# A change to a kernel

A Trainium2 kernel in raw Bass. Each change is traced through the code before it is run; then its result is given, and at the end why.

## The inputs

From the reference program:

~~~python
D_MODEL = 2048
BATCH = 1
SEQ = 256
DEPTH = 1
DEC_BATCH = 8
DEC_SEQ = 1
PAST_LEN = 1024
PAGE_SIZE = 128
N_HEADS = 8
HEAD_DIM = 64
V_DIM = 2 * HEAD_DIM
ATTN_QK = N_HEADS * 2 * HEAD_DIM
ATTN_WIDTH = N_HEADS * V_DIM
D_CONV = 1024
CONV_WIDTH = 3
D_FF = 5632
ROPE_THETA = 500000.0
ROT_DIM = HEAD_DIM // 4
Q_BLOCK = 128
LN_EPS = 1e-5
NEG_INF = -1e30
DEEPNORM_ALPHA = (2.0 * DEPTH) ** 0.25
DEEPNORM_BETA = (8.0 * DEPTH) ** -0.25
SPLIT_SIZES = (ATTN_QK, ATTN_QK, ATTN_WIDTH, D_CONV, D_CONV, D_CONV, D_MODEL, D_MODEL)
SPLIT_OFFSETS = [int(o) for o in np.cumsum(SPLIT_SIZES)[:-1]]
D_IN = int(sum(SPLIT_SIZES))
kernel_name = 'hybrid_diffattn_shortconv_macaron_deepnorm_step'
_drawn_inputs = setup_inputs
def setup_inputs(seed: int = 0) -> dict:
    key = jax.random.key(seed)
    ks = jax.random.split(key, 24)
    n_pages = PAST_LEN // PAGE_SIZE
    n_used = DEC_BATCH * n_pages
    n_pool = n_used + (n_used + 3) // 4
    def nrm(k, shape, scale):
        return jax.random.normal(k, shape, jnp.float32) * scale
    return {
        'x_prompt': nrm(ks[0], (BATCH, SEQ, D_MODEL), 1.0),
        'x_sample': nrm(ks[1], (DEC_BATCH, DEC_SEQ, D_MODEL), 1.0),
        'cache_k': nrm(ks[2], (DEPTH, n_pool, PAGE_SIZE, N_HEADS, V_DIM), 1.0),
        'cache_v': nrm(ks[3], (DEPTH, n_pool, PAGE_SIZE, N_HEADS, V_DIM), 1.0),
        'state_conv': nrm(ks[4], (DEPTH, DEC_BATCH, CONV_WIDTH - 1, D_CONV), 1.0),
        'page_table': jax.random.permutation(ks[5], n_pool)[:n_used].reshape(DEC_BATCH, n_pages).astype(jnp.int32),
        'ln_g': 1.0 + nrm(ks[6], (DEPTH, 3, D_MODEL), 0.02),
        'ln_b': nrm(ks[7], (DEPTH, 3, D_MODEL), 0.02),
        'ffn1_w_gate': nrm(ks[8], (DEPTH, D_MODEL, D_FF), D_MODEL ** -0.5),
        'ffn1_w_up': nrm(ks[9], (DEPTH, D_MODEL, D_FF), D_MODEL ** -0.5),
        'ffn1_w_down': nrm(ks[10], (DEPTH, D_FF, D_MODEL), D_FF ** -0.5 * DEEPNORM_BETA),
        'w_in': nrm(ks[11], (DEPTH, D_MODEL, D_IN), D_MODEL ** -0.5),
        'conv_w': nrm(ks[12], (DEPTH, CONV_WIDTH, D_CONV), CONV_WIDTH ** -0.5),
        'lambda_q1': nrm(ks[13], (DEPTH, HEAD_DIM), 0.1),
        'lambda_k1': nrm(ks[14], (DEPTH, HEAD_DIM), 0.1),
        'lambda_q2': nrm(ks[15], (DEPTH, HEAD_DIM), 0.1),
        'lambda_k2': nrm(ks[16], (DEPTH, HEAD_DIM), 0.1),
        'subln_g': 1.0 + nrm(ks[17], (DEPTH, V_DIM), 0.02),
        'w_attn_out': nrm(ks[18], (DEPTH, ATTN_WIDTH, D_MODEL), ATTN_WIDTH ** -0.5 * DEEPNORM_BETA),
        'w_conv_out': nrm(ks[19], (DEPTH, D_CONV, D_MODEL), D_CONV ** -0.5 * DEEPNORM_BETA),
        'w_o': nrm(ks[20], (DEPTH, D_MODEL, D_MODEL), D_MODEL ** -0.5 * DEEPNORM_BETA),
        'ffn2_w_gate': nrm(ks[21], (DEPTH, D_MODEL, D_FF), D_MODEL ** -0.5),
        'ffn2_w_up': nrm(ks[22], (DEPTH, D_MODEL, D_FF), D_MODEL ** -0.5),
        'ffn2_w_down': nrm(ks[23], (DEPTH, D_FF, D_MODEL), D_FF ** -0.5 * DEEPNORM_BETA),
    }
def setup_inputs(seed=0):
    import zlib
    import numpy as np
    out = dict(_drawn_inputs(seed))
    spreads = {}
    factors = {'lambda_q1': 7.841, 'lambda_k1': 8.0, 'lambda_q2': 7.725, 'lambda_k2': 8.0, 'subln_g': 8.0}
    for name, (base, spread) in spreads.items():
        noise = np.random.default_rng([zlib.crc32(name.encode()), seed]).standard_normal(out[name].shape)
        drawn = base * np.exp(spread * noise) if base else spread * noise
        out[name] = __import__('jax').numpy.asarray(drawn.astype(out[name].dtype))
    for name, factor in factors.items():
        out[name] = (out[name] * factor).astype(out[name].dtype)
    return out
~~~

## The kernel

This version passes the check below. Parts that the changes do not touch are left out, as marked.

~~~python
import itertools
from contextlib import ExitStack, contextmanager
import numpy as np
import concourse.bass as bass
from concourse import mybir
ALU = mybir.AluOpType
ACT = mybir.ActivationFunctionType
F32 = mybir.dt.float32
F32R = mybir.dt.float32r
I32 = mybir.dt.int32
AX = mybir.AxisListType.X
P = 128
D = 2048
T = 256
B = 8
N = T + B
F = 5632
HEADS, HD, VD = 8, 64, 128
DC = 1024
PAGE, PAGES = 128, 8
DT, FT, AT = D // P, F // P, DC // P
KC, MC = 2, 4
RING = 4
LEAD = 3
WARM = 10
WC = MC * P
ALPHA = 2.0 ** 0.25
# ... lines 28 to 38 stand in the diff
ROT = 8
SLOTS = PAGES + 1
PT = 2
PAGE_SLOTS = 9
SEQS = 4
GROUPS = B // SEQS
HEAD_STATS = 22
LATE = DT - MC
# ... lines 47 to 52 left out
    def add(self, by=1):
# ... lines 54 to 80 left out
def program(nc, a, out):
    with ExitStack() as ctx:
        def sem(name):
            return ctx.enter_context(nc.semaphore(name))
# ... lines 85 to 94 left out
        TILE = N * 4
# ... lines 96 to 99 left out
        y_norm = at("y_norm", [P, DT, N], F32, x_at + DT * TILE)
# ... lines 101 to 103 left out
        ident = at("ident", [P, P])
        ones = at("ones", [P, P])
# ... lines 106 to 116 left out
        pick = at("pick", [P, GROUPS, HEADS, SEQS])
# ... lines 118 to 120 left out
        one_sum = at("one_sum", [P, N])
        sq_sum = at("sq_sum", [P, N])
# ... lines 123 to 125 left out
        mean_sq = at("mean_sq", [P, N])
        rstd = at("rstd", [P, N])
        two_sum = at("two_sum", [P, KC, N], F32, mean_at)
        eps = at("eps", [P, 2])
# ... lines 130 to 154 left out
        s_sums = at("s_sums", [P, DC], F32, area)
# ... lines 156 to 161 left out
        o_all = z_q
# ... lines 163 to 200 left out
        o_new = at("o_new", [P, HEADS, B], F32, ln_at + 1536)
# ... lines 202 to 209 left out
        ps = ctx.enter_context(nc.psum_tensor("ps", [P, 8, 512], F32))
# ... lines 211 to 226 left out
        out_of = [sem("out_of_banks0"), sem("out_of_banks1")]
# ... lines 228 to 231 left out
        dve_step = sem("dve_step")
# ... lines 233 to 236 left out
        ln_first_sum = sem("ln_first_sum")
        ln_shifted = sem("ln_shifted")
        ln_squared = sem("ln_squared")
        ln_partial = sem("ln_partial")
# ... lines 241 to 246 stand in the diff
        ln_scaled = sem("ln_scaled")
        ln_out = sem("ln_out")
        y_from_act = sem("y_from_act")
        y_from_dve = sem("y_from_dve")
        y_from_pool = sem("y_from_pool")
        ln_mean_copied = sem("ln_mean_copied")
# ... lines 253 to 306 left out
        seqs_out = sem("seqs_out")
# ... lines 308 to 321 left out
        q_scratch = nc.dram_tensor("q_scratch", [B, DC], F32, kind="Internal").ap()
        block = ctx.enter_context(nc.Block())
        K_CH, H_CH, A_CH = DT // KC, FT // KC, AT // KC
        FFN_PAIRS = F // WC
        OUT_PAIRS = D // WC // 2
        C_PAIRS = 3 * DC // (2 * WC)
        G_PAIRS = 2 * D // (2 * WC)
        CONSTS, MADE = 16 * 7, 13
        SHIFT_AFTER, SUMS_AFTER = 1, 1
        RAW_STEPS = DT + 2
        PAIRS_EARLY = PAIRS - 1
        PANELS = []
        for name, w, col, count, chunks in (
                ("k", "w_in", DC, 2, K_CH), ("v", "w_in", 2 * DC, 2, K_CH), ("c", "w_in", 3 * DC, 6, K_CH),
                ("conv_gate", "w_in", 6 * DC + D, 4, K_CH), ("conv_out", "w_conv_out", 0, 4, A_CH),
                ("attn_gate", "w_in", 6 * DC, 4, K_CH)):
            for i in range(count):
# ... lines 339 to 345 stand in the diff
        K_MULT = [9 + 3 * j // 2 if j < 50 else 84 + 19 * (j - 50) // 10 for j in range(PAGES_K)]
        SOFTMAX = [K_MULT[PAGES_K // 2 - 1] + 2, K_MULT[-1] + 2]
        SOFTMAX_BANKS = (7, 6), (4, 5)
        NEW_TOKEN = 12, 10
        V_STEP = 72, 78, 88, 94, 100, 107, 113, 120, 123, 127, 131, 134, 137, 140, 144, 147
        SUMS_OUT = [V_STEP[PAGES * (g + 1) - 1] for g in range(GROUPS)]
# ... lines 352 to 354 left out
        NORMED = (0, 1, 2), (3, 4), (5, 6, 7)
        NORM = [HEAD[heads[-1]] + VALUES + 5 for heads in NORMED]
# ... lines 357 to 372 left out
        def _(sp):
# ... lines 374 to 379 left out
            def x_pair(i):
                two = slice(KC * i, KC * (i + 1))
# ... lines 382 to 419 left out
            def pages(x):
                for i, (_, kind, n_) in enumerate(PAGE_ORDER):
# ... lines 422 to 429 left out
                    if i >= PAGE_SLOTS:
                        _, was, m = PAGE_ORDER[i - PAGE_SLOTS]
                        if was == "k":
                            sp.wait_ge(k_free, m + 1)
                        else:
                            sp.wait_ge(v_free, m // SEQS + 1)
# ... lines 436 to 451 left out
            for i in range(PAIRS - 2):
                two = slice(KC * i, KC * (i + 1))
                if KC * i in POOL_SHIFTS:
                    sp.wait_ge(y_from_pool, KC)
# ... lines 456 to 462 stand in the diff
            sp.wait_ge(conv_stored, 16 * 2)
        @block.gpsimd
        def _(pool):
            nc.gpsimd.memset(ones[:], 1.0).then_inc(made, 1)
            nc.gpsimd.memset(ident[:], 0.0).then_inc(made, 1)
            nc.gpsimd.memset(mask[:], 0.0).then_inc(made, 1)
            nc.gpsimd.memset(eps[:, 0:1], LN_EPS / ALPHA ** 2).then_inc(made, 1)
            nc.gpsimd.memset(eps[:, 1:2], LN_EPS).then_inc(made, 1)
            nc.gpsimd.memset(pick[:], 0.0).then_inc(made, 1)
            pool.wait_ge(made, 6)
            nc.gpsimd.affine_select(out=ident[:], in_=ident[:], compare_op=ALU.not_equal, fill=1.0, base=0,
# ... lines 474 to 477 left out
            for g in range(GROUPS):
                for part in range(2):
                    if part == 1:
                        pool.wait_ge(made, 10 + 2 * g)
                    nc.gpsimd.affine_select(out=pick[:, g], in_=pick[:, g], compare_op=ALU.not_equal, fill=1.0,
# ... lines 483 to 519 left out
            for i in POOL_CENTRES:
                two = y[:, KC * i:KC * (i + 1)]
# ... lines 522 to 528 left out
        def _(pe):
            n = Count()
            uses = [Count(), Count()]
# ... lines 532 to 543 left out
            def panel_chunk(banks, hi, lo, c, chunks, ready=None, first_bank=None, last_bank=None):
                pe.wait_ge(w_lo_ready, n.add() + RING)
                s = (n.n - 1) % RING
                if c == 0 and ready is not None:
                    for k in range(KC):
                        pe.wait_ge(*ready(k))
                        for m in range(MC):
                            if k == 0:
                                bank_free(banks, m, first_bank, last_bank)
                            mm = products(banks, s, m, k, hi, lo, k, False)
# ... lines 554 to 557 left out
                for m in range(MC):
                    if c == 0:
                        bank_free(banks, m, first_bank, last_bank)
                    for k in range(KC):
                        kt = c * KC + k
                        mm = products(banks, s, m, k, hi, lo, kt, kt == chunks * KC - 1)
# ... lines 564 to 574 left out
            def side_by_side(hi, lo, chunks, ready):
                for k in range(KC):
                    for s in range(2):
# ... lines 578 to 582 left out
                        for m in range(MC):
                            if k == 0:
                                bank_free(s, m, None, None)
                            mm = products(s, s, m, k, hi, lo, k, False)
# ... lines 587 to 591 left out
            def panel_by_tile(banks, hi, lo, chunks):
# ... lines 593 to 598 left out
                for m in range(MC):
                    for c, s in zip((chunks - 2, chunks - 1), slots):
                        for k in range(KC):
                            kt = c * KC + k
                            mm = products(banks, s, m, k, hi, lo, kt, kt == chunks * KC - 1)
# ... lines 604 to 616 left out
            def first_panels(k):
                for banks, c in itertools.product(range(2), range(K_CH)):
# ... lines 619 to 623 left out
                    for m in range(MC):
# ... lines 625 to 627 left out
                        for kk in range(KC):
# ... lines 629 to 633 left out
                            mm = nc.tensor.matmul(acc, wl, hi, start=False, stop=(kt == DT - 1))
                        if m == MC - 1:
                            mm.then_inc(w_used, 1)
                        elif c == K_CH - 1:
                            mm.then_inc(tile_done, 1)
                    if banks == 0 and c == SUMS_AFTER:
                        pe.wait_ge(ln_partial, 2 * k)
                        pe.wait_ge(out_of[1], uses[1](MC))
                        all_features(MC, one_sum[:], True, True).then_inc(ln_sums, 1)
                        all_features(MC + 1, sq_sum[:], True, True).then_inc(ln_sums, 1)
# ... lines 644 to 651 left out
                done = 1 + FFN_PAIRS * (k - 1)
                out_and_norm(norm, h_hi, h_lo, H_CH, ready=lambda kt: (h_ready, done + kt // MC + 1))
            def banks_free():
                for banks in range(2):
# ... lines 656 to 661 stand in the diff
                        pe.wait_ge(ln_first, k)
                        all_features(0, one_sum[:], True, True).then_inc(ln_first_sum, 1)
                panel(0, hi, lo, chunks, ready=ready)
                panel(1, hi, lo, chunks, after=first_tiles)
                panel(0, hi, lo, chunks, first_bank=(ln_shifted, 3 * k - 2))
                if k < NORMS:
                    panel(1, hi, lo, chunks)
                    return
# ... lines 670 to 681 stand in the diff
                                             z[:, t, j * P:(j + 1) * P], ident[:])
                mm.then_inc(turned, 1)
            def to_rows():
                nc.tensor.transpose(ps[0:ROWS, 4, 0:P], s_cols[:], ident[:]).then_inc(turned, 1)
            pe.sem_inc(w_used, RING)
            for banks in range(2):
                pe.sem_inc(out_of[banks], MC)
            pe.wait_ge(made, 1)
            for _ in range(WARM):
                nc.tensor.matmul(ps[:, 2 * MC - 1, 0:P], ones[:], ones[:], start=True, stop=True)
            ffn(1, 0, 1)
            first_panels(1)
            def prompt_scores(h):
# ... lines 695 to 699 left out
                if h > NORMED[0][-1]:
                    pe.wait_ge(o_turned, sum(h > heads[-1] for heads in NORMED))
                    pe.wait_ge(o_new_ready, sum(x + new < HEAD[h] for x, new in zip(SOFTMAX, NEW_TOKEN)))
                for c in range(2):
                    q, k = z_q[c * HD:(c + 1) * HD, h], z_k[c * HD:(c + 1) * HD, h]
                    nc.tensor.matmul(ps[:, 4 + c, 0:P], q[:, 0:P], k[:, 0:P], start=True, stop=True)
                    mm = nc.tensor.matmul(ps[:, 4 + c, P:3 * P], q[:, P:T], k[:, 0:T], start=True, stop=True)
                mm.then_inc(sc_done, 1)
            def turn_attention(h):
                pe.wait_ge(at_ready, h + 1)
                for b in range(3):
                    mm = nc.tensor.transpose(ps[:, 4, b * P:(b + 1) * P], attn[:, b], ident[:])
# ... lines 712 to 718 left out
            def turn_out(i):
                pe.wait_ge(o_normed, i + 1)
                for k in range(len(NORMED[i]) * PT):
                    mm = nc.tensor.transpose(ps[:, 4 + k // 4, (k % 4) * P:(k % 4 + 1) * P],
                                             o_tok[:, k // PT, k % PT], ident[:])
                mm.then_inc(o_kept, 1)
            def page_values(step):
# ... lines 726 to 731 left out
                for half in range(2):
                    for k in range(SEQS):
                        at_page = PAD * (1 - g) + (k * SLOTS + j) * 2 * HEADS
                        rows = slice(k * P // SEQS, (k + 1) * P // SEQS)
                        mm = nc.tensor.matmul(ps[rows, 6 + half], s_flat[:, at_page:at_page + P // SEQS].bitcast(F32),
# ... lines 737 to 739 left out
            def middle(x):
# ... lines 741 to 766 left out
                for g in range(GROUPS):
                    turn, sums = SOFTMAX_BANKS[g]
                    if x == SOFTMAX[g] - 1:
# ... lines 770 to 772 left out
                        nc.tensor.transpose(ps[0:64, turn, 0:P], s_max[:], ident[:]).then_inc(ss_turned, 1)
                    if x == SOFTMAX[g] + 1:
                        pe.wait_ge(ss_diag, g + 1)
                        nc.tensor.matmul(ps[:, turn, 0:64], ones[0:64], s_diag[:], start=True, stop=True).then_inc(ss_bcast, 1)
                    if x == SOFTMAX[g] + 7:
                        pe.wait_ge(ss_sums, g + 1)
                        nc.tensor.matmul(ps[:, sums, 0:64], ones[:], s_max[:], start=True, stop=True).then_inc(ss_den, 1)
                    if x == SOFTMAX[g] + NEW_TOKEN[g]:
                        pe.wait_ge(ss_attn, g + 1)
                        nc.tensor.matmul(ps[:, sums, 0:SEQS * HEADS], ones[:], s_attn(g)[:, :, PAGES], start=True, stop=True
# ... lines 783 to 788 left out
                        if step == PAGES:
                            pe.wait_ge(ss_split, 2)
                            pe.wait_ge(sums_kept, 1)
                        page_values(step)
# ... lines 793 to 800 stand in the diff
                    nc.tensor.matmul(ps[:, 7, 0:B * HEADS], ones[:], o_sqs[:], start=True, stop=True).then_inc(os_sumsq, 1)
            x = 0
            for name, i, _, _, chunks in PANELS:
                if name == "conv_out" and i == 0:
                    pe.wait_ge(yc_ready, 2)
                hi, lo = (yc_hi, yc_lo) if name == "conv_out" else (x_hi, x_lo)
                for c in range(chunks):
                    panel_chunk(0, hi, lo, c, chunks, ready=x_split(DT) if x < K_CH else None)
# ... lines 809 to 812 left out
            ffn(2, 2 * DT, 3)
        @block.scalar
        def _(sc):
# ... lines 816 to 835 left out
            def first_chunks():
                for k in range(KC):
                    for s in range(2):
# ... lines 839 to 845 left out
                        if s == 0:
                            sc.wait_ge(x_in_first if k == 0 else x_in[0], 16)
                            nc.scalar.activation(x_hi[:, k], y_norm[:, k], ACT.Copy
                                                 ).then_inc(x_hi_first if k == 0 else x_hi_ready, 1)
            def hi_pair(k, i):
                if k == 0:
                    two = slice(KC * i, KC * (i + 1))
                    sc.wait_ge(x_in[i], 16)
                    nc.scalar.activation(x_hi[:, two], y_norm[:, two], ACT.Copy).then_inc(x_hi_ready, 1)
                    return
                for t in range(KC * i, KC * (i + 1)):
                    sc.wait_ge(ln_scaled, (k - 1) * DT + t + 1)
# ... lines 858 to 864 stand in the diff
                    split_hi(2)
                    hi_pair(0, i)
                split_hi(3)
            def raw_tiles(k, tiles):
                for t in tiles:
                    nc.scalar.activation(raw[:, raw_slot(t, 0), 0:N], y[:, t], ACT.Copy,
                                         scale=ln_g[:, k - 1, t:t + 1]).then_inc(raw_hi_ready, 1)
            def first_panel_out(banks, func, dst):
                for m in range(MC):
                    sc.wait_ge(first_scaled, scaled.add())
                    nc.scalar.activation(dst[:, m], dst[:, m], func, bias=first_wg[:, banks, m, 1:2]).then_inc(first_out, 1)
# ... lines 876 to 879 left out
            def up_out(i, before, chunks):
                split_hi(before)
                at_.skip_panel(1, chunks)
                h_high(i, (out_of[1], out_n[1]()))
# ... lines 884 to 910 left out
            def out_and_norm(k, chunks):
# ... lines 912 to 932 left out
                for m in range(MC):
                    sc.wait_ge(out_of[1], out_n[1](m + 1 - MC))
                    square(slice(DT - MC + m, DT - MC + m + 1))
                if k < NORMS:
                    split_hi(1)
                    nc.scalar.activation(late_columns(0), late_gb(k), ACT.Copy).then_inc(raw_hi_ready, 1)
                    raw_tiles(k, range(LATE, DT))
                    split_hi(1)
                    sc.wait_ge(ln_mean, k)
                    nc.scalar.activation(mean_sq[:], mean[:], ACT.Square).then_inc(ln_mean_sq, 1)
                    split_hi(1)
                    sc.wait_ge(ln_var, k)
                    nc.scalar.activation(rstd[:], sq_sum[:], ACT.Sqrt, bias=eps[:, 0:1]).then_inc(ln_std, 1)
                    split_hi(1)
                    for i in range(PAIRS_EARLY):
                        hi_pair(k, i)
# ... lines 949 to 952 left out
                                first_panel_out(0, ACT.Identity, z_q)
                            else:
                                first_panel_out(0, ACT.Silu, first_gu[:, 0])
                            split_hi(1)
# ... lines 957 to 966 stand in the diff
                                         scale=ln_g[:, k - 1, t:t + 1]).then_inc(y_from_act, 1)
                two = slice(DT - 2 * KC, DT - KC)
                sc.wait_ge(y_from_act, len(ACT_SHIFTS))
                sc.wait_ge(y_from_dve, 1)
                sc.dma_start(out["y_t"].rearrange("(t p) n -> p t n", p=P)[:, two], y_norm[:, two]).then_inc(y_stored, 16)
            def tokens(dst, bank):
                k = tokens.n = tokens.n + 1
                sc.wait_ge(turned, k)
                nc.scalar.activation(dst, ps[:, bank:bank + 2].rearrange("p b n -> p (b n)"), ACT.Copy).then_inc(tok_ready, 1)
# ... lines 976 to 978 left out
                nc.scalar.activation(dst, ps[0:ROWS, 4, 0:P], ACT.Copy).then_inc(tok_ready, 1)
            tokens.n = 0
            for k in range(KC):
                sc.dma_start(y_norm[:, k], a["x_t"][:, k]).then_inc(x_in_first if k == 0 else x_in[0], 16)
# ... lines 983 to 988 stand in the diff
            def prompt_exp(h):
                sc.wait_ge(sc_max, h + 1)
                for part in range(2):
                    for c in range(2):
                        blocks = prob[:, c, 0:1] if part == 0 else prob[:, c, 1:3]
                        i = 2 * part + c
                        nc.scalar.activation(blocks, blocks, ACT.Exp, bias=stats[:, h, 4 + i:5 + i],
# ... lines 996 to 1000 left out
            def prompt_out(h):
                i = next(i for i, heads in enumerate(NORMED) if h in heads)
# ... lines 1003 to 1005 left out
                for part in range(2):
                    o = ps[:, 5, part * VD:(part + 1) * VD]
# ... lines 1008 to 1035 left out
            for x in range(LEAD, MIDDLE + LEAD):
# ... lines 1037 to 1105 left out
                for half in range(2):
                    if x == CONV + 20 + half:
                        sc.wait_ge(conv_done, half + 1)
                        four = slice(MC * half, MC * (half + 1))
                        nc.scalar.activation(yc_hi[:, four], conv_o[:, four], ACT.Copy).then_inc(conv_hi, 1)
                if x == SUMS_OUT[0] + LEAD + 1:
# ... lines 1112 to 1115 left out
                    nc.scalar.activation(s_sums[:], ps[:, 6:8].rearrange("p c n -> p (c n)"), ACT.Copy,
                                         scale=group_rows[:, 0:1]).then_inc(sums_kept, 1)
# ... lines 1118 to 1120 left out
                if x == BY_HEAD + 7:
                    sc.wait_ge(os_sumsq, 1)
                    nc.scalar.activation(o_sqs[:], ps[:, 7, 0:B * HEADS], ACT.Sqrt,
                                         bias=eps[:, 1:2], scale=1.0 / VD).then_inc(os_std, 1)
# ... lines 1125 to 1133 left out
            with loop(sc, OUT_PAIRS, *at_.steps(A_CH), (panels_m, 2)) as i:
                for banks in range(2):
# ... lines 1136 to 1138 left out
                    four = bass.ds(i * 8 + MC * banks, MC)
# ... lines 1140 to 1144 left out
        def _(v):
# ... lines 1146 to 1150 left out
            def then(ins):
                ins.then_inc(dve_step, 1)
                v.wait_ge(dve_step, own.add())
# ... lines 1154 to 1182 left out
            def over_tiles(x, tiles):
                return x.rearrange("p (a n) -> p a n", a=1).broadcast_to([P, tiles, N])
# ... lines 1185 to 1190 left out
            def centre(i):
                two = y[:, KC * i:KC * (i + 1)]
# ... lines 1193 to 1197 left out
            def first_chunks():
                for k in range(KC):
                    for s in range(2):
# ... lines 1201 to 1207 left out
                        if s == 0:
                            v.wait_ge(x_hi_first if k == 0 else x_hi_ready, 1)
                            V.tensor_tensor(x_lo[:, k], y_norm[:, k], x_hi[:, k].bitcast(F32),
                                            ALU.subtract).then_inc(x_ready, 1)
            def lo_pair(k, i):
                if k == 0:
                    two = slice(KC * i, KC * (i + 1))
                    v.wait_ge(x_hi_ready, i + 1)
                    V.tensor_tensor(x_lo[:, two], y_norm[:, two], x_hi[:, two].bitcast(F32),
                                    ALU.subtract).then_inc(x_ready, KC)
                    return
                for t in range(KC * i, KC * (i + 1)):
                    v.wait_ge(ln_out, (k - 1) * DT + t + 1)
                    V.scalar_tensor_tensor(x_lo[:, t], y_norm[:, t], ln_b[:, k - 1, t:t + 1], x_hi[:, t].bitcast(F32),
                                           ALU.add, ALU.subtract).then_inc(x_ready, 1)
            def constants():
# ... lines 1224 to 1227 left out
                                    ALU.mult).then_inc(lam_prod_ready, 1)
                for g in range(GROUPS):
                    V.tensor_reduce(group_rows[:, g:g + 1], pick[:, g].rearrange("p h s -> p (h s)"), AX, ALU.add
                                    ).then_inc(rows_ready, 1)
# ... lines 1232 to 1238 stand in the diff
                    split_lo(2)
                split_lo(2)
            def raw_tiles(k, tiles):
                for t in tiles:
                    v.wait_ge(raw_hi_ready, RAW_STEPS * (k - 1) + t + (2 if t < LATE else 3))
                    V.scalar_tensor_tensor(raw[:, raw_slot(t, 1), 0:N], y[:, t], ln_g[:, k - 1, t:t + 1],
                                           raw[:, raw_slot(t, 0), 0:N].bitcast(F32), ALU.mult, ALU.subtract).then_inc(raw_ready, 1)
            def norm_and_apply(k, chunks, factor):
                residual_panel(1, chunks, 3 * MC, factor)
                v.wait_ge(out_of[1], out_n[1]())
                sum_four(one_sum, y, 3 * MC).then_inc(ln_partial, 1)
                v.wait_ge(ln_partial, 2 * k - 1)
                v.wait_ge(ln_squared, 7 * k)
                sum_four(sq_sum, y_norm, 3 * MC).then_inc(ln_partial, 1)
                split_lo(2)
                v.wait_ge(ln_sums, 2 * k)
                V.tensor_scalar(mean[:], ps[:, MC, 0:N], 1.0 / D, None, ALU.mult).then_inc(ln_mean, 1)
                v.wait_ge(raw_hi_ready, RAW_STEPS * (k - 1) + LATE + 2)
                V.tensor_tensor(late_columns(1), late_gb(k), late_columns(0).bitcast(F32), ALU.subtract).then_inc(raw_ready, 1)
                raw_tiles(k, range(LATE, LATE + KC))
                v.wait_ge(ln_mean_sq, k)
                V.scalar_tensor_tensor(sq_sum[:], ps[:, MC + 1, 0:N], 1.0 / D, mean_sq[:], ALU.mult,
                                       ALU.subtract).then_inc(ln_var, 1)
# ... lines 1262 to 1294 left out
            def out_and_norm(k, chunks, factor):
# ... lines 1296 to 1318 left out
                for p in range(1, 3):
# ... lines 1320 to 1323 left out
                    then(sum_four(one_sum, y, MC * p))
# ... lines 1325 to 1327 left out
                    v.wait_ge(ln_squared, 7 * k - 6 + p)
                    then(sum_four(sq_sum, y_norm, MC * p))
# ... lines 1330 to 1337 left out
                def add_squares(m, signal=None):
                    v.wait_ge(ln_squared, 7 * k - 3 + m)
                    ins = V.tensor_tensor(sq_sum[:], sq_sum[:], y_norm[:, DT - MC + m], ALU.add)
                    if signal is None:
                        then(ins)
                    else:
# ... lines 1344 to 1349 stand in the diff
                    if m < MC - 2:
# ... lines 1351 to 1379 stand in the diff
                    V.tensor_scalar(y_norm[:, t], y_norm[:, t], ln_g[:, k - 1, t:t + 1], ln_b[:, k - 1, t:t + 1],
                                    ALU.mult, ALU.add).then_inc(y_from_dve, 1)
            def ffn_pair(i, chunks):
                at_.skip_panel(0, chunks)
                up_out(i, 2 * K_CH - chunks, lambda m: (out_of[0], out_n[0](m + 1 - MC)))
            def up_out(i, chunks, gate):
                for m in range(MC):
                    v.wait_ge(*gate(m))
                    wait_tile(m, chunks)
                    V.tensor_tensor(hid[:, m], hid[:, m], ps[:, MC + m, 0:N], ALU.mult).then_inc(out_of[1], 1)
# ... lines 1390 to 1392 left out
            def h_low(i):
                v.wait_ge(h_hi_ready, panels_h.add())
                V.tensor_tensor(h_lo[:, bass.ds(i * MC, MC)], hid[:],
                                h_hi[:, bass.ds(i * MC, MC)].bitcast(F32), ALU.subtract).then_inc(h_ready, 1)
# ... lines 1397 to 1444 left out
            def rope_sample(rows):
                x = rows.rearrange("p (g d) -> p g d", d=HD)
                x1, x2 = x[:, :, 0:ROT], x[:, :, ROT:2 * ROT]
                cos, sin = (rope_cs[:, f].rearrange("p (a r) -> p a r", a=1).broadcast_to([ROWS, 2, ROT]) for f in range(2))
# ... lines 1449 to 1452 left out
                V.tensor_tensor(x1, rope_t[:, 0], rope_t[:, 1], ALU.subtract)
                V.tensor_tensor(x2, rope_t[:, 2], rope_t[:, 3], ALU.add).then_inc(s_roped, 1)
            def rope_prompt():
                for f in range(2):
                    ins = V.tensor_tensor(rot_t[:, f], rot[:], rot_cs[:, f].rearrange("p (a n) -> p a n", a=1)
                                          .broadcast_to([P, 2, T]), ALU.mult)
                then(ins)
                V.tensor_tensor(rot[:, 0], rot_t[:, 0, 0], rot_t[:, 1, 1], ALU.subtract)
                V.tensor_tensor(rot[:, 1], rot_t[:, 0, 1], rot_t[:, 1, 0], ALU.add).then_inc(roped, 1)
# ... lines 1462 to 1467 stand in the diff
            split_lo(1)
            first_means(1, z_q[:, MC:AT], first_scaled)
            def prompt_max(h):
                v.wait_ge(sc_done, h + 1)
                if h >= 1:
                    v.wait_ge(at_ready, h)
                then(V.scalar_tensor_tensor(prob[:].rearrange("p c b k -> p c (b k)"), ps[:, 4:6, 0:3 * P], SCALE,
                                            mask[:].rearrange("p (a b) k -> p a (b k)", a=1).broadcast_to([P, 2, 3 * P]),
# ... lines 1476 to 1480 left out
            def prompt_attn(h):
# ... lines 1482 to 1484 left out
                sums = stats[:, h, 8:12].rearrange("p (i c) -> p i c", c=2)
# ... lines 1486 to 1488 left out
                for i, b in ((0, slice(0, 1)), (1, slice(1, 3))):
                    ins = V.scalar_tensor_tensor(attn[:, b].rearrange("p b k -> p (b k)"),
# ... lines 1491 to 1494 left out
            def head_norm(i):
                heads = slice(NORMED[i][0], NORMED[i][-1] + 1)
                v.wait_ge(o_std, i + 1)
                rstd = stats[:, heads, 20:22]
# ... lines 1499 to 1518 left out
            def softmax(x, g):
                first = SOFTMAX[g]
                turn, sums = SOFTMAX_BANKS[g]
# ... lines 1522 to 1560 left out
            def conv(x):
                taps = [conv_state[:, :, :, 0], conv_state[:, :, :, 1], u[:, :, T:N]]
                for half in range(2):
                    four = slice(MC * half, MC * (half + 1))
# ... lines 1565 to 1569 left out
                    if x == CONV + 5 + 2 * half:
                        for t in range(MC * half, MC * (half + 1)):
                            ins = V.tensor_scalar(conv_o[:, t, 0:T], u[:, t, 0:T], conv_w[:, 2, t:t + 1], None, ALU.mult)
                        then(ins)
                    for back in (1, 2):
                        if x == CONV + 5 + 4 * back + 2 * half:
                            for t in range(MC * half, MC * (half + 1)):
                                ins = V.scalar_tensor_tensor(conv_o[:, t, back:T], u[:, t, 0:T - back], conv_w[:, 2 - back, t:t + 1],
# ... lines 1578 to 1586 left out
                if x == CONV + 2:
                    V.tensor_copy(conv_new[:, :, :, 0], conv_state[:, :, :, 1]).then_inc(conv_new_ready, 1)
                    V.tensor_copy(conv_new[:, :, :, 1], u[:, :, T:N]).then_inc(conv_new_ready, 1)
                    for j in range(3):
                        ins = V.tensor_tensor(conv_t[:, j], taps[j],
# ... lines 1592 to 1607 left out
            for x in range(LEAD, MIDDLE + LEAD):
# ... lines 1609 to 1643 left out
                if x == V_TURN + 7:
# ... lines 1645 to 1654 left out
                for g in range(GROUPS):
                    softmax(x, g)
                conv(x)
                if x == SUMS_OUT[1] + LEAD + 1:
                    v.wait_ge(v_free, 2 * PAGES)
                    v.wait_ge(sums_kept, 1)
                    V.scalar_tensor_tensor(s_sums[:], ps[:, 6:8].rearrange("p c n -> p (c n)"), group_rows[:, 1:2], s_sums[:],
                                           ALU.mult, ALU.add).then_inc(sums_ready, 1)
# ... lines 1663 to 1670 stand in the diff
                    V.scalar_tensor_tensor(o_all[:, :, T:N], o_all[:, :, T:N], subln[:],
                                           o_sqs[:].rearrange("p (h b) -> p h b", b=B), ALU.mult, ALU.mult).then_inc(o_scaled, 1)
                t = (x - (MIDDLE + LEAD - A_CH)) * KC
                if t >= 0:
                    v.wait_ge(o_hi_ready, t // KC + 1)
                    V.tensor_tensor(o_lo[:, t:t + KC], o_all[:, t:t + KC], o_hi[:, t:t + KC].bitcast(F32),
                                    ALU.subtract).then_inc(o_split, 1)
            panels_m = Count()
            with loop(v, OUT_PAIRS, *at_.steps(A_CH), (panels_m, 2)) as i:
                for banks in range(2):
                    split_lo(A_CH - 1)
                    for m in range(MC):
                        wait_tile(m, A_CH)
                        g = sig_attn[:, bass.ds(i * 8 + (MC * banks + m), 1)].rearrange("p a n -> p (a n)")
                        V.tensor_tensor(g, g, ps[:, 4 * banks + m, 0:N], ALU.mult).then_inc(out_of[banks], 1)
                        out_n[banks].add()
                    v.wait_ge(out_of[banks], out_n[banks]())
                    four = bass.ds(i * 8 + MC * banks, MC)
                    V.tensor_tensor(sig_conv[:, four], sig_conv[:, four], sig_attn[:, four], ALU.add).then_inc(m_sum, 1)
                    split_lo(1)
                    v.wait_ge(m_hi_ready, panels_m.add())
                    V.tensor_tensor(m_lo[:, four], sig_conv[:, four], m_hi[:, four].bitcast(F32), ALU.subtract).then_inc(m_ready, 1)
# ... lines 1693 to 1697 left out
    both = np.stack([np.cos(ang), np.sin(ang)]).astype(np.float32)
# ... lines 1699 to 1704 left out
def kernel(**inputs):
# ... lines 1706 to 1732 left out
    heads = (HEADS, VD)
# ... lines 1734 to 1738 left out
~~~

## The check

Each version is built for the chip and then run in the instruction-level simulator with its race detector on. The run must end, and the outputs must be finite and agree with the reference within bounds. A version can fail by a data race, a semaphore race, a deadlock, NaN or inf, wrong values, a read of memory that it has not written, or a refusal by the build. The simulator fills memory that was never written with NaN and refuses most reads of bytes that still belong to an earlier tile.

## Change 1, to the kernel above

~~~diff
--- before.py
+++ after.py
@@ -28,11 +28,12 @@
 LN_EPS = 1e-5
 NORMS = 3
 PAIRS = DT // KC
+POOL_CENTRES = (1, 3, 4, 5, 6)
+BLOCKS, BLOCK, QUARTER = 3, 88, 32
+ACT_SHIFTS = (0, 1, 2, 3, 4, 5, 6, 7, 8, 9, 12, 14)
+POOL_SHIFTS = (10, 11)
+DVE_SHIFTS = (13, 15)
 ROWS = B * AT
-POOL_CENTRES = (2, 3, 4, 5, 6, 7)
-ACT_SHIFTS = (0, 1, 2, 3, 4, 5, 6, 7, 8, 9, 12)
-POOL_SHIFTS = (10, 11)
-DVE_SHIFTS = (13, 14, 15)
 LAMBDA_INIT = 0.8 - 0.6
 SCALE = HD ** -0.5
 NEG = -1e30
@@ -241,6 +242,8 @@
         ln_sums = sem("ln_sums")
         ln_mean = sem("ln_mean")
         ln_mean_sq = sem("ln_mean_sq")
+        ln_inverse = sem("ln_inverse")
+        ln_spread = sem("ln_spread")
         ln_centred = sem("ln_centred")
         ln_var = sem("ln_var")
         ln_std = sem("ln_std")
@@ -339,7 +342,7 @@
                 PANELS.append((name, i, w, col + i * WC, chunks))
         MIDDLE = sum(chunks for *_, chunks in PANELS)
         CHUNKS_BEFORE = FFN_PAIRS * 2 * K_CH + 2 * OUT_PAIRS * H_CH + 2 * K_CH
-        Q_TURN, K_TURN, V_TURN, LAMBDA_SUM = 2, 2 * K_CH, 4 * K_CH + 2, 11
+        Q_TURN, K_TURN, V_TURN, LAMBDA_SUM = 2, 2 * K_CH, 4 * K_CH + 2, 2 * K_CH
         Q_ROPE, K_ROPE, ROT_BACK = 17, 26, 4 * 16
         LATE_STORES = 149
         PAGES_K, STEP_PAGES = B * PAGES, SEQS
@@ -456,7 +459,8 @@
                 else:
                     sp.wait_ge(y_from_act, KC * (i + 1))
                 sp.dma_start(y_out[:, two], y_norm[:, two]).then_inc(y_stored, 16)
-            sp.wait_ge(y_from_dve, 3)
+            sp.wait_ge(y_from_act, len(ACT_SHIFTS))
+            sp.wait_ge(y_from_dve, 2)
             sp.dma_start(y_out[:, DT - KC:DT], y_norm[:, DT - KC:DT]).then_inc(y_stored, 16)
             sp.wait_ge(y_stored, 16 * PAIRS)
             sp.wait_ge(kv_stored, 16 * 2)
@@ -656,6 +660,11 @@
                     pe.wait_ge(out_of[banks], uses[banks](MC))
             def all_features(bank, x, start, stop):
                 return nc.tensor.matmul(ps[:, bank, 0:N], ones[:], x, start=start, stop=stop)
+            def by_block(bank, x, start, stop):
+                for j in range(BLOCKS):
+                    mm = nc.tensor.matmul(ps[QUARTER * j:QUARTER * (j + 1), bank, 0:BLOCK], ones[:, 0:QUARTER],
+                                          x[:, BLOCK * j:BLOCK * (j + 1)], start=start, stop=stop, skip_group_check=True)
+                return mm
             def out_and_norm(k, hi, lo, chunks, ready=None):
                 def first_tiles(c):
                     if c == SHIFT_AFTER:
@@ -670,12 +679,21 @@
                 panel_by_tile(1, hi, lo, chunks)
                 pe.wait_ge(ln_partial, 2 * k - 1)
                 all_features(0, one_sum[:], True, False)
+                by_block(1, one_sum[:], True, False)
+                pe.wait_ge(ln_squared, 7 * k - 1)
+                by_block(2, y_norm[:, DT - 2], True, False)
+                pe.wait_ge(out_of[1], uses[1](MC))
+                by_block(1, y[:, DT - 1], False, True).then_inc(ln_sums, 1)
                 pe.wait_ge(ln_partial, 2 * k)
-                all_features(1, sq_sum[:], True, False)
-                pe.wait_ge(out_of[1], uses[1](MC))
-                all_features(0, y[:, DT - 1], False, True).then_inc(ln_sums, 1)
+                by_block(2, sq_sum[:], False, False)
                 pe.wait_ge(ln_squared, 7 * k)
-                all_features(1, y_norm[:, DT - 1], False, True).then_inc(ln_sums, 1)
+                by_block(2, y_norm[:, DT - 1], False, True).then_inc(ln_sums, 1)
+                all_features(0, y[:, DT - 1], False, True).then_inc(ln_mean, 1)
+                pe.wait_ge(ln_inverse, 1)
+                for j in range(BLOCKS):
+                    row = slice(QUARTER * j, QUARTER * j + 1)
+                    mm = nc.tensor.matmul(ps[:, 1 + j, 0:BLOCK], ones[row], rstd[row, 0:BLOCK], start=True, stop=True)
+                mm.then_inc(ln_spread, 1)
             def to_tokens(z, j, bank):
                 for t in range(AT):
                     mm = nc.tensor.transpose(ps[:, bank + t // 4, (t % 4) * P:(t % 4 + 1) * P],
@@ -793,8 +811,8 @@
                 if x == BY_HEAD:
                     pe.wait_ge(sums_ready, 1)
                     for h in range(HEADS):
-                        mm = nc.tensor.matmul(ps[:, 6, h * B:(h + 1) * B].rearrange("p (g k) -> p g k", g=GROUPS),
-                                              s_sums[:, h * VD:(h + 1) * VD], pick[:, :, h], start=True, stop=True)
+                        at_col = (h % MC) * (P - 1)
+                        mm = nc.tensor.transpose(ps[:, 6 + h // MC, at_col:at_col + P], s_sums[:, h * VD:(h + 1) * VD], ident[:])
                     mm.then_inc(by_head, 1)
                 if x == BY_HEAD + 3:
                     pe.wait_ge(os_square, 1)
@@ -858,7 +876,6 @@
                     nc.scalar.activation(x_hi[:, t], y_norm[:, t], ACT.Identity,
                                          bias=ln_b[:, k - 1, t:t + 1]).then_inc(ln_out, 1)
             def split_with_x():
-                hi_pair(0, 1)
                 split_hi(1)
                 hi_pair(0, 2)
                 for i in range(3, PAIRS):
@@ -957,10 +974,12 @@
                     split_hi(1)
                     return
                 sc.wait_ge(ln_sums, 2 * k - 1)
-                nc.scalar.activation(mean_sq[:], ps[:, 0, 0:N], ACT.Square, scale=1.0 / D).then_inc(ln_mean_sq, 1)
+                by_row = slice(0, BLOCKS * QUARTER)
+                nc.scalar.activation(mean_sq[by_row, 0:BLOCK], ps[by_row, 1, 0:BLOCK], ACT.Square, scale=1.0 / D).then_inc(ln_mean_sq, 1)
+                sc.wait_ge(ln_var, k)
+                nc.scalar.activation(rstd[by_row, 0:BLOCK], sq_sum[by_row, 0:BLOCK], ACT.Sqrt, bias=eps[by_row, 0:1]).then_inc(ln_std, 1)
+                sc.wait_ge(ln_mean, k)
                 nc.scalar.activation(mean[:], ps[:, 0, 0:N], ACT.Copy, scale=1.0 / D).then_inc(ln_mean_copied, 1)
-                sc.wait_ge(ln_var, k)
-                nc.scalar.activation(rstd[:], sq_sum[:], ACT.Sqrt, bias=eps[:, 0:1]).then_inc(ln_std, 1)
                 for t in ACT_SHIFTS:
                     sc.wait_ge(ln_scaled, (k - 1) * DT + KC * (t // KC + 1))
                     nc.scalar.activation(y_norm[:, t], y_norm[:, t], ACT.Identity, bias=ln_b[:, k - 1, t:t + 1],
@@ -983,6 +1002,7 @@
             sc.wait_ge(made, 6)
             nc.scalar.activation(warm[:], eps[:, 1:2], ACT.Silu)
             first_chunks()
+            hi_pair(0, 1)
             split_hi(LEAD - 2)
             ffn(0, norm=1)
             at_.skip_panel(1, K_CH)
@@ -1232,7 +1252,6 @@
                 V.tensor_scalar(neg_eye[:], ident[0:ROWS, 0:ROWS], -NEG, NEG, ALU.mult, ALU.add)
                 then(V.tensor_scalar(subln[:], subln[:], 1.0 - LAMBDA_INIT, None, ALU.mult))
             def split_with_x():
-                lo_pair(0, 1)
                 split_lo(1)
                 for i in range(2, PAIRS):
                     lo_pair(0, i)
@@ -1344,6 +1363,7 @@
                         ins.then_inc(signal, 1)
                 def add_sums(m):
                     if m == MC - 1:
+                        add_squares(1, ln_partial)
                         return
                     v.wait_ge(out_of[1], out_n[1]())
                     ins = V.tensor_tensor(one_sum[:], one_sum[:], y[:, DT - MC + m], ALU.add)
@@ -1351,29 +1371,31 @@
                         then(ins)
                     else:
                         ins.then_inc(ln_partial, 1)
-                    if m > 0:
-                        add_squares(m - 1)
-                    if m == MC - 2:
-                        add_squares(m, ln_partial)
+                    if m == 1:
+                        add_squares(0)
                 residual_panel(1, chunks, 3 * MC, factor, after=add_sums)
                 v.wait_ge(ln_sums, 2 * k)
                 v.wait_ge(ln_mean_sq, k)
-                V.scalar_tensor_tensor(sq_sum[:], ps[:, 1, 0:N], 1.0 / D, mean_sq[:], ALU.mult,
-                                       ALU.subtract).then_inc(ln_var, 1)
+                by_row = slice(0, BLOCKS * QUARTER)
+                V.scalar_tensor_tensor(sq_sum[by_row, 0:BLOCK], ps[by_row, 2, 0:BLOCK], 1.0 / D, mean_sq[by_row, 0:BLOCK],
+                                       ALU.mult, ALU.subtract).then_inc(ln_var, 1)
                 def centre_last(i):
                     two = y[:, KC * i:KC * (i + 1)]
                     then(V.scalar_tensor_tensor(two, over_tiles(ps[:, 0, 0:N], KC), -1.0 / D, two, ALU.mult, ALU.add))
-                v.wait_ge(ln_mean_copied, 1)
+                v.wait_ge(ln_std, k)
+                V.reciprocal(rstd[by_row, 0:BLOCK], rstd[by_row, 0:BLOCK]).then_inc(ln_inverse, 1)
+                v.wait_ge(ln_mean, k)
                 centre_last(0)
-                v.wait_ge(ln_std, k)
-                then(V.reciprocal(ps[:, 2, 0:N], rstd[:]))
+                v.wait_ge(ln_spread, 1)
                 for i in range(PAIRS):
                     two = slice(KC * i, KC * (i + 1))
                     if i in POOL_CENTRES:
                         v.wait_ge(ln_centred, POOL_CENTRES.index(i) + 1)
                     elif i > 0:
                         centre_last(i)
-                    V.tensor_tensor(y_norm[:, two], y[:, two], over_tiles(ps[:, 2, 0:N], KC),
+                    V.tensor_tensor(y_norm[:, two].rearrange("p a (j n) -> p a j n", n=BLOCK),
+                                    y[:, two].rearrange("p a (j n) -> p a j n", n=BLOCK),
+                                    ps[:, 1:1 + BLOCKS, 0:BLOCK].rearrange("p (a j) n -> p a j n", a=1).broadcast_to([P, KC, BLOCKS, BLOCK]),
                                     ALU.mult).then_inc(ln_scaled, KC)
                 v.wait_ge(ln_scaled, k * DT)
                 for t in DVE_SHIFTS:
@@ -1462,6 +1484,7 @@
             v.sem_inc(w_lo_ready, RING)
             v.sem_inc(h_ready, 1)
             first_chunks()
+            lo_pair(0, 1)
             split_lo(LEAD - 2)
             ffn(0, norm=1)
             first_panel_out(1, z_q[:, MC:AT])
@@ -1663,8 +1686,16 @@
                 if x == BY_HEAD + LEAD + 1:
                     v.wait_ge(by_head, 1)
                     v.wait_ge(o_new_ready, 2)
-                    V.tensor_tensor(o_all[:, :, T:N], ps[:, 6, 0:HEADS * B].rearrange("p (h b) -> p h b", b=B), o_new[:],
-                                    ALU.add).then_inc(seqs_out, 1)
+                    for half in range(2):
+                        for four in range(2):
+                            heads = slice(MC * four, MC * (four + 1))
+                            sums = ps[:, 6 + four].rearrange("p (h k g x s) -> p x s h g k", h=MC, k=SEQS, g=GROUPS, x=2)[:, half, MC * four]
+                            o = o_all[:, heads, T:N].rearrange("p h (g k) -> p h g k", k=SEQS)
+                            also = o_new[:, heads].rearrange("p h (g k) -> p h g k", k=SEQS) if half == 0 else o
+                            ins = V.tensor_tensor(o, sums, also, ALU.add)
+                        if half == 0:
+                            then(ins)
+                    ins.then_inc(seqs_out, 1)
                 if x == BY_HEAD + 8:
                     v.wait_ge(os_std, 1)
                     then(V.reciprocal(o_sqs[:], o_sqs[:]))
~~~

### Trace

1. The hunks, in order.
- Constants: `POOL_CENTRES` becomes (1,3,4,5,6); `BLOCKS, BLOCK, QUARTER` = 3, 88, 32; tile 14 moves from `DVE_SHIFTS` to `ACT_SHIFTS`.
- New semaphores `ln_inverse`, `ln_spread`.
- `LAMBDA_SUM` goes from 11 to 16.
- SP: the last store waits `y_from_act` 12, `y_from_dve` 2.
- PE: `by_block`; the last norm uses banks 0, 1, 2, then three K=1 matmuls into banks 1 to 3.
- PE at `BY_HEAD`: transposes into banks 6 and 7 at `at_col`.
- ACT and DVE: `hi_pair(0, 1)` and `lo_pair(0, 1)` move earlier; `mean_sq`, `rstd`, `sq_sum` shrink to [96, 88].
- DVE: `add_squares` reordered; the reciprocal goes to SBUF; `o_all` samples are read from banks 6 and 7.

2. Squares. `ln_squared` at 7k-3, 7k-2, 7k-1, 7k marks tiles 12 to 15 (`7 * k - 3 + m`). DVE adds tile 12 at m=1 and tile 13 at m=3. PE adds tile 14 (wait 7k-1), `sq_sum` (wait `ln_partial` 2k) and tile 15 (wait 7k). Each tile enters once. `ln_partial` still rises twice: at m=2 for `one_sum`, at m=3 for `sq_sum`. 3·88 = 264 = N.

3. Accumulation. `by_block` writes partitions 0-31, 32-63, 64-95, with `start=True` once per quadrant. The Trainium skill, PSUM — Partial Sum Buffer, states that groups in different quadrants of one bank are independent. Bank 0's group stays open meanwhile, in its own bank. `y[:, 15]` is read after `out_of[1]`, the same wait as before.

4. Statistics chain for k=3. `ln_sums` 5 lets ACT Square read bank 1 and raise `ln_mean_sq` to 3. `ln_sums` 6 with `ln_mean_sq` 3 lets DVE read bank 2 and raise `ln_var` to 3. Sqrt gives `ln_std` 3, the reciprocal gives `ln_inverse` 1, and PE gives `ln_spread` 1. `ln_mean` stands at 2 after norms 1 and 2, and PE raises it to 3 before waiting on `ln_inverse`. No cycle forms. The spread overwrites banks 1 and 2 only after `ln_inverse`, which follows both reads. PE's reads of `sq_sum` precede `ln_sums` 6, and hence DVE's overwrite.

5. Spread matmuls. Rows 0, 32, 64 each go to their own bank (1, 2, 3), so different row tiles share no bank. Both operands start at the same partition, and `rstd` was written on partitions 0-95. Bank 3's release from the third panel runs through DVE ahead of `ln_inverse` in its queue.

6. Bank 0 readers. The old DVE code had `v.wait_ge(ln_mean_copied, 1)` before `centre_last(0)`, which kept ACT's copy of `ps[:, 0, 0:N]` apart from DVE's read. The new code waits only on `ln_mean`. ACT runs Sqrt, waits `ln_mean` 3, then reads bank 0. DVE waits `ln_std` 3, runs the reciprocal, waits `ln_mean` 3, then reads bank 0 on all 128 partitions. Does anything order the two reads? Both follow the same Sqrt and the same increment. The next DVE wait, `ln_spread`, comes after `centre_last(0)` and depends only on PE. The same PSUM page states that any two engines on one bank and quadrant collide, ScalarE read against VectorE read included. So ACT's copy and `centre_last(0)` are unordered accesses to bank 0, and they start at nearly the same moment. The later `centre_last(2)` follows `ln_centred` 1 from GpSimd, whose waits are left out.

7. Output counts. `ACT_SHIFTS` has 12 entries, the last being tile 14, and DVE shifts 13 then 15. SP's last pair (14, 15) waits 12 and 2. ACT's store of pair (12, 13) waits 12 and `y_from_dve` 1. Both are reachable and cover their tiles. `ln_centred` indices run 1 to 5 for five GpSimd pairs; DVE centres pairs 0, 2, 7.

8. Transposes at `BY_HEAD`. `at_col` is 0, 127, 254, 381, and the last ends at 509 ≤ 512. Neighbouring heads overlap by one column: head h+1's column 0 overwrites head h's column 127. Columns 509 to 511 are not rewritten. All transposes use the full array, and matmuls complete in program order. The dtype is fp32, so the two-slot write rule for narrow transposes does not apply.

9. The DVE read. The rearrange gives s = 512/64 = 8, and the address is h·128 + k·32 + g·16 + x·8 + s. With s fixed at 4·four, the column inside head h's block is address − 127h = k·32 + g·16 + x·8 + 4·four + h. That is partition k·32 + g·16 + x·8 + (true head) of `s_sums`, a diagonal pick. The lowest address in bank 6 for h=1 is 128, inside 127..254. The largest inner column is 96+16+8+4+3 = 127, for h=3 in bank 7, at address 508, which no later transpose overwrites. Heads with h<3 reach at most 126, so the overwritten column 127 is never read. No address passes 508. Whether this equals the old `pick` selection rests on the `affine_select` lines, which are left out. The 32-row stride per k agrees with `rows = slice(k * P // SEQS, ...)` and the 16 with `2 * HEADS`.

10. Ordering there. `then(ins)` on the second instruction of half 0 comes before half 1 reads `o`. It is attached to the later of the two DVE instructions on an in-order queue. Each instruction has one PSUM input and three free dims. The transposes follow `sums_ready`, which follows the DVE and ACT reads of banks 6 and 7. The `os_sumsq` matmul into bank 7 waits `os_square`; its link to `seqs_out` is in lines left out.

11. Moved splits. The order of increments on `x_hi_ready` and `x_ready` is unchanged: pair 0, pair 1 (wait `i + 1` = 2), then pair 2. `hi_pair(0, 1)` waits only on the DMA `x_in[1]`, and `lo_pair(0, 1)` only on ACT. SP's issue of that DMA is left out. The `LAMBDA_SUM` users are also left out; the new value 16 equals `K_TURN`, and a bank clash there cannot be tested from the printed lines.

12. Weighing. Counts, accumulation groups and the diagonal read close. The one fault that the printed lines show is in step 6: with `ln_mean_copied` no longer awaited by DVE, ACT and DVE read PSUM bank 0 without order, on every schedule. It is met in the last norm, before any output store. The build could refuse the partition-offset matmuls earlier, but no printed rule points to it. The forecast is a PSUM bank conflict reported as a data race. If two reads of one bank go unreported, the version would pass.

Verdict before the run: it fails with a data race (chance of passing: 42 in 100).

### Result

The version failed with a data race.

~~~text
PsumBankConflict: PSUM bank conflict (core 0): DVE READ(ps) and the earlier Activation READ(ps) both use PSUM bank 0, partitions 0-31, and nothing orders them: the earlier instruction is Activation instruction #1164 and engine DVE is only synchronized with Activation instructions through #1163.
Prior Instruction I-18656 : ACT Activation wait:S[ln_mean]>=3 out=[dt.float32@mean_74_set:[[264, 128], [1, 264]]] in=[dt.float32@ps_set:[[4096, 128], [1, 264]], 0, 0.00048828125, 0] func=ActivationFunctionType.Copy  update:S[ln_mean_copied]++1
Current Instruction I-21217 : DVE TensorScalarPtr wait:S[ln_mean]>=3 out=[dt.float32@y_51_set:[[4224, 128], [1, 528]]] in=[dt.float32@ps_set:[[4096, 128], [0, 2], [1, 264]], -0.00048828125, dt.float32@y_51_set:[[4224, 128], [1, 528]]] op0=AluOpType.mult reverse0=False op1=AluOpType.add reverse1=False apply_transpose=False is_tensor_scalar_addr=False is_scalar_tensor_tensor=True is_tensor_tensor_scan=False negate_second_output=False  update:S[dve_step]++1
~~~

## Trying a fix

Step 6 found this fault. ACT instruction #1164 is the `ln_mean_copied` copy; the DVE instruction is `centre_last(0)`. Both wait only for `ln_mean` 3 and read bank 0. DVE is synchronized only through #1163, likely the Sqrt. A repair must restore DVE's dropped wait for `ln_mean_copied`.

~~~diff
--- before.py
+++ after.py
@@ -1386,4 +1386,5 @@
                 V.reciprocal(rstd[by_row, 0:BLOCK], rstd[by_row, 0:BLOCK]).then_inc(ln_inverse, 1)
                 v.wait_ge(ln_mean, k)
+                v.wait_ge(ln_mean_copied, 1)
                 centre_last(0)
                 v.wait_ge(ln_spread, 1)
~~~

The copy raises `ln_mean_copied` on completion, so DVE's read of bank 0 now follows ACT's. No cycle forms: the copy needs PE's `ln_mean` 3, which PE raises before waiting for `ln_inverse`, and DVE raises `ln_inverse` before the new wait. The main risk is a fault hidden so far in the spread through banks 1 to 3 or in its broadcast read. The `BY_HEAD` transposes come earlier in the run and their values were not compared yet. Chance of passing: 82 in 100.

The patched version passed the check.

The run confirms that one wait closes the reported pair; the patched version was not run on a chip. The patch cures the fault and gives up only the overlap of ACT's copy with `centre_last(0)`. "A repair must restore" is too strong: ordering ACT's copy after DVE's read would also part them.

## Why change 1 failed

The rule that decides the case comes from the Trainium skill, PSUM — Partial Sum Buffer: two engines must not access one bank and 32-partition quadrant at once, reads against reads included. Before the change, `v.wait_ge(ln_mean_copied, 1)` stood before `centre_last(0)` and kept the two reads apart. A chip would be harmed too when the reads overlap (not run): that page reports a collision error and mostly wrong data for colliding readers.

The trace in hindsight. Step 6 decided it. Its "start at nearly the same moment" is not shown by the code, since DVE runs the reciprocal between the Sqrt and `centre_last(0)`; the missing order does not depend on it. Step 12's "before any output store" is supported only for the `y_t` stores: the lines that issue the stores counted by `kv_stored` and `conv_stored` are left out. The doubt in step 12 over unreported read pairs is settled: the checker reports them. The patched version differs from the failing one in one added line, so its run settles, in the simulator only, the diagonal read of step 9 and the `LAMBDA_SUM` move of step 11. Steps 6 (GpSimd's waits), 9, 10 and 11 rested partly on left-out lines and said so; step 5's release of bank 3 also rested on left-out lines and did not. The trace named no second fault, and the run of the patched version showed none.

To carry over. When a change replaces a wait on another engine's completion semaphore with a wait on the producer's semaphore, list every engine that accesses that PSUM bank after the same increment. Accesses by two different engines to one bank and quadrant need an order between them, even when both only read.
